# A change to a kernel

A Trainium2 kernel in raw Bass. Each change is traced through the code before it is run; then its result is given, and at the end why.

## The inputs

From the reference program:

~~~python
D_MODEL = 1024
BATCH = 1
SEQ = 256
DEPTH = 1
D_MIX = D_MODEL
D_CONV = D_MIX // 2
D_RET = D_MIX - D_CONV
N_RET_HEADS = 4
RET_HEAD_DIM = D_RET // N_RET_HEADS
CONV_WIDTH = 31
CHUNK = 128
D_FF = ((8 * D_MODEL // 3 + 255) // 256) * 256
D_PLE = 256
ROPE_BASE = 10000.0
EPS = 1e-6
D_IN = 2 * D_CONV + 4 * D_RET
GRID_W = 64
MEM_LEN = 256
HG_HEADS = 8
HG_DIM = 128
HG_WIDTH = HG_HEADS * HG_DIM
HG_CHUNK = 64
NA_HEADS = 8
NA_DIM = 64
NA_WIDTH = NA_HEADS * NA_DIM
NA_KH = 8
NA_KW = 16
CA_HEADS = 4
CA_DIM = 128
CA_WIDTH = CA_HEADS * CA_DIM
N_BRANCH = 3
D_FF_2 = 2816
CONV_W = 3
F_FLOOR = 1e-12
MASK_NEG = -1e30
IN_SIZES = (HG_WIDTH,) * 5 + (NA_WIDTH,) * 3 + (CA_WIDTH,) + (D_MODEL,) * N_BRANCH
IN_COLS = sum(IN_SIZES)
_drawn_inputs = setup_inputs
def setup_inputs(seed=0):
    out = dict(first_inputs(seed))
    for name, value in second_inputs(seed + 1).items():
        if name != "x":
            out[name + "_2"] = value
    return out
def setup_inputs(seed=0):
    import zlib
    import numpy as np
    out = dict(_drawn_inputs(seed))
    spreads = {}
    factors = {'mix_pre_norm': 4.206,
     'conv_dw_b': 4.367,
     'conv_ln_w': 7.924,
     'conv_ln_b': 8.0,
     'mix_post_norm': 7.139,
     'ffn_pre_norm': 7.204,
     'ffn_post_norm': 8.0,
     'ple_post_norm': 27.666,
     'norm_mix_2': 8.0,
     'hg_gnorm_2': 8.0,
     'na_rpb_2': 33.574,
     'mem_norm_2': 21.428,
     'norm_ffn_2': 19.438,
     'conv_b_2': 39.753,
     'norm_final_2': 21.562}
    for name, (base, spread) in spreads.items():
        noise = np.random.default_rng([zlib.crc32(name.encode()), seed]).standard_normal(out[name].shape)
        drawn = base * np.exp(spread * noise) if base else spread * noise
        out[name] = __import__('jax').numpy.asarray(drawn.astype(out[name].dtype))
    for name, factor in factors.items():
        out[name] = (out[name] * factor).astype(out[name].dtype)
    return out
~~~

## The kernel

This version passes the check below. Parts that the changes do not touch are left out, as marked.

~~~python
from contextlib import ExitStack
import numpy as np
import concourse.bass as bass
from concourse import mybir
P = 128
D = 1024
S = 256
KT = D // P
DC = 512
DFF = 2816
FT = DFF // P
CW = 31
# ... lines 13 to 17 left out
HG = 8
# ... lines 19 to 22 left out
UNITS = 4
UB = 8
SBUF_WORDS = 52912
ARENA_KIB = 84
PJ = 3
# ... lines 28 to 33 left out
STAGES = [
# ... lines 35 to 37 left out
    ("memk", 0, 2, 16, "act"), ("wout", 0, 1, 64, "acc"),
    ("proj", 0, 1, 0, "act"), ("wout_x", 0, 2, 0, "dve"), ("proj", 1, 2, 0, "act"), ("wout_x", 2, 2, 0, "dve"),
    ("proj", 3, 1, 0, "act"),
    ("ff", 0, 22, 16, "dve"), ("down", 0, 1, 8 * FT, "acc"), ("down_x", 0, 4, 0, "dve"),
# ... lines 42 to 54 stand in the diff
SUM_BANKS = (PJ, 2)
def filled_banks(n):
# ... lines 57 to 62 stand in the diff
    return (SUM_BANKS[j % 2],) if name in WIDE else filled_banks(n)
def earlier_fills(n):
    found = set()
    for b in filled_banks(n):
        before = [m for m in RING if m < n and b in filled_banks(m) + read_banks(m)]
        found.update(before[-1:])
    return sorted(found)
FIRST_BLOCK = [sum(f[2] for f in FILLS[:n]) for n in range(len(FILLS) + 1)]
NBLOCKS = FIRST_BLOCK[-1]
NSLOTS = NBLOCKS // 16
NUNITS = NBLOCKS // UB
_ENDS = sorted({FIRST_BLOCK[n + 1] for n in range(len(FILLS)) if FIRST_BLOCK[n + 1]} | {UB * (u + 1) for u in range(NUNITS)})
STEP = {end: n + 1 for n, end in enumerate(_ENDS)}
def fill_step(n):
    return STEP[FIRST_BLOCK[n + 1]]
def unit_step(u):
    return STEP[UB * (u + 1)]
_BUSY = [(INDEX[("hi", 0)], INDEX[("cq", 1)])]
_DVE_ONLY = [(INDEX[("conv", 0)], INDEX[("wout", 0)]),
# ... lines 82 to 89 stand in the diff
    if u == 0 or _within(u, _POOL_ONLY):
        return "pool"
    if _within(u, _DVE_ONLY):
# ... lines 93 to 95 left out
LO_ENGINE = [_lo_engine(u) for u in range(NUNITS)]
# ... lines 97 to 106 left out
GAINS = ("mix_pre", "mem", "mix_post", "ffn_pre", "ffn_post", "ple_post", "mix2", "ffn2", "final")
TOKEN_NORMS = [("mix_pre", 0), ("mix_pre", 1), ("mem", 0), ("mem", 1),
               ("mix_post", 0), ("ffn_pre", 0), ("mix_post", 1), ("ffn_pre", 1), ("ffn_post", 0), ("ffn_post", 1),
               ("ple_post", 0), ("ple_post", 1), ("mix2", 0), ("mix2", 1),
               ("ffn2", 0), ("ffn2", 1), ("final", 0), ("final", 1)]
# ... lines 112 to 118 stand in the diff
LEVELS = [1, 2, 4, 8, 16, 32, 64]
MASKED = 5
NCONST = NPARAM + MASKED * 32
def lo_count(u, who):
    return sum(1 for e in LO_ENGINE[:u + 1] if e == who)
def ahead_target(n):
    return min(NUNITS, FIRST_BLOCK[n] // UB + UNITS)
# ... lines 126 to 131 left out
def program(nc, x_tok, mem_tok, pt, wstream, wproj, vecs, gains, consts, rope_tab, decay_tab, rpb, out, toep, uconv):
    ctx = ExitStack()
    with ctx:
        def sb(name, shape):
            return ctx.enter_context(nc.sbuf_tensor(name, [P] + shape, F32))
        def sem(name):
            return ctx.enter_context(nc.semaphore(name))
        base = nc.sbuf_base
        fence = sb("fence", [SBUF_WORDS])
        top = [(base + 31) // 32 * 32]
        def place(name, shape, dt=F32, offset=None):
# ... lines 143 to 148 left out
        w_hi = place("w_hi", [UNITS, UB, P], R32)
        w_lo = place("w_lo", [UNITS, UB, P], R32)
        h_both = place("h", [KT, 2, S], R32)
# ... lines 152 to 161 left out
        part = place("part", [len(HALVED), 4])
# ... lines 163 to 166 left out
        gate_tmp = place("gate_tmp", [2, 2, S])
        prod_tmp = place("prod_tmp", [2, S])
# ... lines 169 to 172 left out
        def at(kib, name, *shape, dt=F32):
            assert 1024 * kib + 4 * np.prod(shape) <= 1024 * ARENA_KIB, name
            return place(name, list(shape), dt, offset=arena + int(1024 * kib))
# ... lines 176 to 188 left out
        mem_n = at(51, "mem_n", 2, KT, S, dt=R32)
        u4 = at(51, "u4", len(PACKED) * 4, UW)
        w_conv = at(67, "w_conv", len(PACKED), 4 * PACKS, 32)
        mem = at(25, "mem", 2, D)
# ... lines 193 to 207 left out
        k_mix = [gate_tmp[:].rearrange("p a b s -> p (a b) s"),
                 at(80, "k_mix", 4, S)[:]]
        v_na = at(72, "v_na", 2, DC)
        q_ca = at(76, "q_ca", CA, S)
        toep_t = at(0, "toep_t", NA, 6 * 64)
# ... lines 213 to 219 stand in the diff
        probs_t = at(52, "probs_t", 2, 2 * S)
        o_na = at(56, "o_na", 2, 4, S, dt=R32)
        o_ca = at(64, "o_ca", 2, 4, S, dt=R32)
        ksum = sq
        gate_hg = sq
        q_s = y
        q_na, k_na = y[:, 0:4], y[:, 4:8]
# ... lines 227 to 232 stand in the diff
        acc = ctx.enter_context(nc.psum_tensor("acc", [P, 2, D], F32))
        acc4 = acc[:].rearrange("p t (b a s) -> p (t b) a s", b=2, a=2)
# ... lines 235 to 243 left out
        hi_ready = sem("hi_ready")
        lo_ready = {"dve": sem("lo_ready_dve"), "pool": sem("lo_ready_pool")}
        pe_step = sem("pe_step")
# ... lines 247 to 264 left out
        proj_done = sem("proj_done")
        hg_hi = sem("hg_hi")
# ... lines 267 to 273 stand in the diff
        stat_done = sem("stat_done")
        root_done = sem("root_done")
# ... lines 276 to 312 left out
        hg_root = sem("hg_root")
# ... lines 314 to 324 left out
        turned = sem("turned")
        pt_ready = sem("pt_ready")
# ... lines 327 to 333 stand in the diff
        dve_chain = sem("dve_chain")
        act_chain = sem("act_chain")
# ... lines 336 to 344 left out
        def fi(name, j=0):
            return INDEX[(name, j)]
        def bank(name, j):
            b = read_banks(fi(name, j))[0]
            return acc4[:, b - PJ - 1] if b > PJ else ring[:, b]
        def wide(name, j):
            a, b = filled_banks(fi(name, j))
            return acc4[:, 2:4] if a == 6 else ring[:, a:b + 1]
        def wait_summed(eng, name, j):
            eng.wait_ge(summed, WIDE_FILLS.index((name, j)) + 1)
        def flat(b):
# ... lines 356 to 371 stand in the diff
            return (freed_count(fi(name, j), "dve") - 1) % 2
        def wait_gate_slot(eng, name, j):
            d = freed_count(fi(name, j), "dve") - 1
            if d >= 2:
                eng.wait_ge(freed["dve"], d - 1)
        def wait_read(eng, name, j):
            n = fi(name, j)
            eng.wait_ge(freed[FILLS[n][3]], freed_count(n, FILLS[n][3]))
# ... lines 380 to 388 left out
        SIDE_FILLS = [(name, j) for name, j, _, _ in FILLS if name in ("hi", "hg", "nq", "nk", "nv", "cq")]
        LEVEL_AFTER = {1: 0, 3: 1, 5: 2, 7: 3, 9: 4, 11: 5, 12: 6}
# ... lines 391 to 397 stand in the diff
        def unit_of_raw(u):
            return raw[:, (u // 2) % RAW, UB * (u % 2):UB * (u % 2) + UB]
        def as_f32(v):
            return v.bitcast(F32)
        def partners(first, b):
# ... lines 403 to 407 left out
        def _(sp):
            def load_row(name):
                row = bass.AP(tensor=gains.tensor, offset=gains.offset + GAINS.index(name) * D, ap=[[0, P], [1, D]])
                sp.dma_start(gain[name][:], row).then_inc(load_gain[name], 16)
            row = bass.AP(tensor=gains.tensor, offset=gains.offset + GAINS.index("mix_pre") * D, ap=[[D, 1], [1, D]])
            sp.dma_start(pre_row[0:1], row).then_inc(load_gain["mix_pre"], 16)
            sp.dma_start(x[:, 0], x_tok[:, 0]).then_inc(load_x[0], 16)
            sp.dma_start(con[:, 0:P], consts[:, 0:P]).then_inc(load_ident, 16)
            sp.dma_start(x[:, 1], x_tok[:, 1]).then_inc(load_x[1], 16)
            for n in range(NSLOTS):
                if n >= RAW:
                    for who in ("dve", "pool"):
# ... lines 420 to 426 stand in the diff
                        for hd in range(NA):
                            off = (hd * 15 + 5 - half) * P
                            src = bass.AP(tensor=toep.tensor, offset=toep.offset + off, ap=[[1, 64], [P, 6], [1, 64]])
                            sp.dma_start(toep_t[64 * half:64 * half + 64, hd].rearrange("p (d c) -> p d c", c=64),
                                         src).then_inc(toep_load, 16)
                sp.dma_start(raw[:, n % RAW], wstream[n]).then_inc(slot_ready[n % RAW], 16)
                if n == 0:
                    sp.dma_start(vec[:], vecs).then_inc(load_params, 16)
                    sp.dma_start(con[:, P:NPARAM], consts[:, P:NPARAM]).then_inc(load_params, 16)
                if n == 1:
                    sp.dma_start(mem[:], mem_tok).then_inc(load_mem, 16)
                    load_row("mem")
                if n == 6:
                    sp.dma_start(rope[:], rope_tab).then_inc(load_side, 16)
                    sp.dma_start(decay[:], decay_tab).then_inc(load_side, 16)
                    sp.dma_start(con[:, NPARAM:], consts[:, NPARAM:]).then_inc(load_side, 16)
                if n == 8:
                    sp.wait_ge(pad_ready, 2)
                    sp.wait_ge(freed["dve"], freed_count(fi("conv", 3), "dve"))
                    rows = bass.AP(tensor=uconv.tensor, offset=uconv.offset,
                                   ap=[[CW + 1 + S, P], [P * (CW + 1 + S), len(PACKED)], [1, CW + 1 + S]])
                    sp.dma_start(rows, conv_in[:, PACKED[0]:PACKED[0] + len(PACKED)]).then_inc(conv_stored, 16)
                if n == 9:
                    sp.wait_ge(conv_stored, 16)
                    for a in range(TAPS):
                        rows = bass.AP(tensor=uconv.tensor, offset=uconv.offset + a,
                                       ap=[[CW + 1 + S, 32], [32 * (CW + 1 + S), len(PACKED) * 4], [1, UW]])
                        sp.dma_start(u4[32 * a:32 * a + 32], rows).then_inc(conv_loaded, 16)
                if n == FIRST_BLOCK[fi("wout")] // 16 + 2:
                    sp.wait_ge(sc_done, SC_RO + RET)
                    sp.dma_start(p_in[:], pt).then_inc(load_ple, 16)
                    sp.dma_start(w_ple[:], wproj).then_inc(load_ple, 16)
                if n == FIRST_BLOCK[fi("wout")] // 16 + 3:
                    sp.wait_ge(packed_conv, len(PACKED))
                    load_row("mix_post")
                    load_row("ffn_pre")
                if n == FIRST_BLOCK[fi("ff", 4)] // 16:
                    sp.wait_ge(pe_step, fill_step(fi("ff", 0)))
                    load_row("ffn_post")
# ... lines 466 to 472 stand in the diff
                    load_row("final")
            for p in range(3):
                tt, half = divmod(p, 2)
                sp.wait_ge(out_ready, p + 1 if p < 2 else 4)
                sp.dma_start(out[:, tt, 512 * half:512 * half + 512], y_tok[:, tt, 512 * half:512 * half + 512]
                             ).then_inc(stored, 16)
            sp.wait_ge(stored, 64)
        @block.gpsimd
        def _(pool):
            chain = [0]
            def link(ins):
                chain[0] += 1
                ins.then_inc(pool_chain, 1)
                return chain[0]
            nc.gpsimd.memset(conv_in[:, :, 0:CW - 1], 0.0).then_inc(pad_ready, 1)
            nc.gpsimd.memset(conv_in[:, :, CW - 1 + S:], 0.0).then_inc(pad_ready, 1)
            nc.gpsimd.memset(prod_tmp[:, 0, 0:P], 0.0).then_inc(zero_ready, 1)
            pool.wait_ge(zero_ready, 1)
            pool.dma_start(toep, prod_tmp[0:NA * 15, 0, 0:P]).then_inc(toep_zero, 16)
# ... lines 492 to 494 left out
            def feed(target):
                for u in range(fed[0], target):
                    if LO_ENGINE[u] == "pool":
                        pool.wait_ge(hi_ready, u + 1)
                        nc.gpsimd.tensor_tensor(w_lo[:, u % UNITS], unit_of_raw(u), as_f32(w_hi[:, u % UNITS]),
                                                ALU.subtract).then_inc(lo_ready["pool"], 1)
                fed[0] = max(fed[0], target)
# ... lines 502 to 505 left out
            for i in range(len(PACKED)):
                c = VEC["dw_p"] + i * 4 * PACKS
# ... lines 508 to 517 stand in the diff
                a = link(nc.gpsimd.affine_select(out=lo, in_=lo, compare_op=ALU.is_ge, fill=-1e30, base=55,
                                                 pattern=[[0, NA * 6], [-1, 48]], channel_multiplier=-1))
                pool.wait_ge(pool_chain, a)
                nc.gpsimd.affine_select(out=hi, in_=hi, compare_op=ALU.is_ge, fill=-1e30, base=-56,
# ... lines 522 to 531 left out
        def _(act):
            A = nc.scalar.activation
            chain = [0]
            fed = [0]
            def feed(target):
                for u in range(fed[0], target):
                    if u % 2 == 0:
                        act.wait_ge(slot_ready[(u // 2) % RAW], 16 * (u // 2 // RAW + 1))
                    if u >= UNITS:
                        act.wait_ge(pe_step, unit_step(u - UNITS))
                    nc.scalar.copy(w_hi[:, u % UNITS], unit_of_raw(u)).then_inc(hi_ready, 1)
                fed[0] = max(fed[0], target)
# ... lines 544 to 573 left out
            def turned_hi(stage, k):
                act.wait_ge(t_turned, 4 * TURNS.index(stage) + k + 1)
                nc.scalar.copy(turned_h(stage, k, 0), turned_bank(stage, k)).then_inc(t_hi, 1)
# ... lines 577 to 587 left out
            def level_keys(i):
                b = LEVELS[i]
                act.wait_ge(level_ready, i + 1)
                for half in range(2):
                    dst = k_mix[half].rearrange("p a s -> p (a s)").rearrange("p (n two b) -> p n two b", two=2, b=b)
                    nc.scalar.copy(dst, partners(k_f[:, 4 * half:4 * half + 4], b)).then_inc(mix_keys, 1)
            def wait_fill(name, j, behind=True):
                n = fi(name, j)
                side = n - fi("hi", 0)
                if LEVEL_AFTER.get(side, MASKED) < MASKED:
                    level_keys(LEVEL_AFTER[side])
                feed(split_target(n))
                act.wait_ge(pe_step, fill_step(n))
                if behind:
                    feed(behind_target(n))
            def copy_fill(name, j, dst, func=None, view=None):
                wait_fill(name, j)
                src = bank(name, j)[:]
# ... lines 606 to 756 left out
            def spread_far(i):
                b = LEVELS[i]
                act.wait_ge(sc_done, SC_LEVEL + 1 + i + 1)
                banks = [sc[2]] if b == 32 else [sc[3], sc[0]]
                heads = HG // len(banks)
                for n, bank_ in enumerate(banks):
                    for lo in range(0, P, b):
                        shift = b if lo % (2 * b) == 0 else -b
                        ins = nc.scalar.copy(near(lo, b, shift)[:, heads * n:heads * n + heads],
# ... lines 766 to 783 left out
            for e, (name, j) in enumerate(SIDE_FILLS):
                if (name, j) == ("nq", 0):
                    prime(ACT.Sqrt)
                if name in ("hi", "nv"):
                    dst = (v_hg if name == "hi" else v_na)[:, :, 256 * j:256 * j + 256]
# ... lines 789 to 805 left out
            def att_exp(a):
                act.wait_ge(logits_ready, a + 1)
                for t in range(2):
                    if HEADS[a][0] == "na":
                        src, scale = probs[:, a % 2, t * S:t * S + S], 1.0
                    else:
                        src, scale = sc[a % 2][:, t * S:t * S + S], float(P) ** -0.5
                    ins = A(probs[:, a % 2, t * S:t * S + S], src, ACT.Exp, bias=soft[:, a % 2, 0, t:t + 1],
                            scale=scale, accum_out=soft[:, a % 2, 1, t:t + 1])
                ins.then_inc(exp_ready, 1)
            def att_turn(a):
# ... lines 817 to 819 left out
                nc.scalar.copy(probs_t[:, a % 2], sc[2][:]).then_inc(pt_ready, 1)
            def att_out(a):
                kind, i = HEADS[a]
# ... lines 823 to 825 left out
                if kind == "ca":
                    nc.scalar.copy(o_ca[:, 0, i], sc[3][:, 0:S]).then_inc(o_att, 1)
                else:
                    nc.scalar.copy(o_na[:, 0, i // 2], sc[3][:, 0:S]).then_inc(o_att, 1)
            def att_slot(i):
                if i < NHEADS:
                    att_exp(i)
                if 1 <= i <= NHEADS:
# ... lines 834 to 850 stand in the diff
            x_squares("wout2", "ffn2", 0)
            x_half_squares("wout2", 0)
            turned_hi("wout2", 0)
            x_half_squares("wout2", 1)
# ... lines 855 to 859 left out
            for j in range(24):
                if j < 22:
# ... lines 862 to 865 left out
                    for i in range(2):
                        ins = A(gate_tmp[:, j % 2, i], bank("up", j)[:, i], ACT.Identity,
                                bias=col("conv_b", 22 * i + j), scale=col("conv_w", 44 + 22 * i + j))
                    ins.then_inc(up_lin, 1)
# ... lines 870 to 888 left out
        def _(dve):
            V = nc.vector
            chain = [0]
            def link(ins):
                chain[0] += 1
                ins.then_inc(dve_chain, 1)
                return chain[0]
            def after(n):
                dve.wait_ge(dve_chain, n)
# ... lines 898 to 904 left out
            def feed(target):
                for u in range(fed[0], target):
                    if LO_ENGINE[u] == "dve":
                        dve.wait_ge(hi_ready, u + 1)
                        V.tensor_tensor(w_lo[:, u % UNITS], unit_of_raw(u), as_f32(w_hi[:, u % UNITS]),
                                        ALU.subtract).then_inc(lo_ready["dve"], 1)
                fed[0] = max(fed[0], target)
            def feed_fill(name, j):
                feed(split_target(fi(name, j)))
            def feed_behind(name, j):
                feed(behind_target(fi(name, j)))
# ... lines 916 to 944 left out
            def half_summed(stage, half):
# ... lines 946 to 951 left out
                scale = 0.5 if stage == "wout2" else 1.0
# ... lines 953 to 958 left out
            def turned_lo(stage, k):
                dve.wait_ge(t_hi, 4 * TURNS.index(stage) + k + 1)
                V.tensor_tensor(turned_h(stage, k, 1), turned_bank(stage, k), as_f32(turned_h(stage, k, 0)),
                                ALU.subtract).then_inc(freed["dve"], 1)
            def wait_gate(count):
                dve.wait_ge(gate_done, count)
# ... lines 965 to 1163 left out
            for d, (stage, f, k, q) in enumerate((("hff", f_f, k_f, q_f), ("hfb", f_b, k_b, q_b))):
                for j in range(4):
# ... lines 1166 to 1183 left out
                    ins = V.tensor_tensor(q[:, two], q_s[:, two], f[:, two], ALU.mult)
            ins.then_inc(level_ready, 1)
            dve.wait_ge(level_ready, 1)
            def masks(i):
# ... lines 1188 to 1194 left out
                src = level_bank(i).rearrange("p (a c) -> p a c", c=32)
                V.copy_predicated(st_near, m, src).then_inc(st_mask, 1)
            def grow(i):
# ... lines 1198 to 1201 left out
                nb = HG * S // (2 * b)
# ... lines 1203 to 1239 left out
            def att_logits(a):
                par = a % 2
                dve.wait_ge(scored, a + 1)
                if a == CA:
                    dve.wait_ge(toep_sel, 2)
                if a >= 2:
                    dve.wait_ge(turned, a - 1)
                if HEADS[a][0] == "na":
                    for t in range(2):
                        d0 = (3 - 2 * t - 1) * 64
                        rows = lambda v: v.rearrange("p (r c) -> p r c", c=64)
                        n = link(V.scalar_tensor_tensor(out=rows(probs[:, par, t * S:t * S + S]),
                                                        in0=rows(sc[par][:, t * S:t * S + S]), scalar=64.0 ** -0.5,
                                                        in1=rows(toep_t[:, HEADS[a][1], d0:d0 + S])[:, :, ::-1],
                                                        op0=ALU.mult, op1=ALU.add))
                    after(n)
                    src, scale = probs[:, par], -1.0
                else:
                    src, scale = sc[par][:], -float(P) ** -0.5
                n = link(V.tensor_reduce(soft[:, par, 0], src.rearrange("p (t j) -> p t j", t=2), AX.X, ALU.max))
                after(n)
                V.tensor_scalar(soft[:, par, 0], soft[:, par, 0], scale, None, ALU.mult).then_inc(logits_ready, 1)
            def att_norm(a):
                par = a % 2
                dve.wait_ge(exp_ready, a + 1)
                after(link(V.reciprocal(soft[:, par, 2], soft[:, par, 1])))
                for t in range(2):
                    ins = V.tensor_scalar(probs[:, par, t * S:t * S + S], probs[:, par, t * S:t * S + S],
                                          soft[:, par, 2, t:t + 1], None, ALU.mult)
                ins.then_inc(p_ready, 1)
            def att_lo(a):
                kind, i = HEADS[a]
                if kind == "na" and i % 2 == 0:
                    return
                n = i if kind == "ca" else CA + i // 2
# ... lines 1275 to 1318 stand in the diff
                wait_sum(dve, "wout2", tt)
                V.scalar_tensor_tensor(out=x[:, tt], in0=acc[:, tt], scalar=0.5, in1=x[:, tt], op0=ALU.mult,
                                       op1=ALU.add).then_inc(x_ready, 1)
# ... lines 1322 to 1326 left out
            half_eps("wout2")
# ... lines 1328 to 1333 left out
            for j in range(24):
                if j < 22:
# ... lines 1336 to 1344 left out
                    for i in range(2):
# ... lines 1346 to 1349 left out
                        ins = V.scalar_tensor_tensor(out=t[:, 0:S - 1], in0=b[:, i, 1:S], scalar=col("conv_w", 88 + ct),
# ... lines 1351 to 1380 left out
        def _(pe):
            mm = nc.tensor.matmul
            at_block = [0]
            PASSES = ((0, 0), (0, 1), (1, 0))
            def take(count=1):
                b = at_block[0]
                at_block[0] += count
                u = b // UB
                if b % UB == 0:
                    pe.wait_ge(lo_ready[LO_ENGINE[u]], lo_count(u, LO_ENGINE[u]))
                if count == 1:
                    return [w[:, u % UNITS, b % UB] for w in (w_hi, w_lo)]
                return [w[:, u % UNITS, b % UB:b % UB + count].rearrange("p a b -> p (a b)") for w in (w_hi, w_lo)]
            def step(ins, end):
                if end in STEP:
                    ins.then_inc(pe_step, 1)
            def open_fill(name, j):
                n = fi(name, j)
                for m in earlier_fills(n):
                    if name in WIDE and FILLS[m][0] == name:
                        wait_summed(pe, *FILLS[m][:2])
                    else:
                        pe.wait_ge(freed[FILLS[m][3]], freed_count(m, FILLS[m][3]))
                assert at_block[0] == FIRST_BLOCK[n] or FILLS[n][2] == 0
                return wide(name, j) if name in WIDE else bank(name, j)
            def tile_out(dst, src, kts=KT, ready=None, turn=0):
                for n in range(kts):
                    kt = (n + turn) % kts
                    w = take()
                    if ready is not None:
                        ready(n)
                    for i, (a, b) in enumerate(PASSES):
                        last = mm(dst, w[a], src[:, b, kt], start=n == 0 and i == 0, stop=n == kts - 1 and i == 2)
                    step(last, at_block[0])
            def first_pair(name, j, stage):
                b = open_fill(name, j)
                for i in range(2):
                    u = at_block[0] // UB
                    at_block[0] += UB
                    for n, (w, part_of) in enumerate(((w_hi, 0), (w_lo, 0), (w_hi, 1))):
                        if n == 0:
                            pe.wait_ge(hi_ready, u + 1)
                        if n == 1:
                            pe.wait_ge(lo_ready[LO_ENGINE[u]], lo_count(u, LO_ENGINE[u]))
                        for kt in range(KT):
                            if i == 0 and n == 0 and kt % 4 == 0:
                                pe.wait_ge(t_hi, 4 * TURNS.index(stage) + 3 + kt // 4)
                            if i == 0 and n == 2 and kt % 4 == 0:
                                wait_turned(stage, 2 + kt // 4)
                            last = mm(b[:, i], w[:, u % UNITS, kt], h[:, part_of, kt], start=n == 0 and kt == 0,
                                      stop=n == 2 and kt == KT - 1)
                    step(last, at_block[0])
            def wide_pair(name, j, ready=None):
# ... lines 1434 to 1446 stand in the diff
                for tt in range(2):
                    c = slice(tt * P, tt * P + P)
                    for half in range(2):
# ... lines 1450 to 1452 left out
                        for i in range(2):
                            u = first + i
                            if tt == 0 and half == 0:
                                pe.wait_ge(hi_ready, u + 1)
# ... lines 1457 to 1459 left out
                for i in range(2):
                    u = first + i
                    pe.wait_ge(lo_ready[LO_ENGINE[u]], lo_count(u, LO_ENGINE[u]))
# ... lines 1463 to 1483 left out
            def wait_turned(name, k):
                pe.wait_ge(freed["dve"], freed_count(fi(name + "_x", k), "dve"))
            def h_turned(name):
                def ready(kt):
                    if kt % 4 == 0:
                        wait_turned(name, 2 + kt // 4)
# ... lines 1490 to 1498 stand in the diff
                    t = (4 * q + c) * P
                    last = nc.tensor.transpose(b[:, c * P:c * P + P], src[:, tt, t:t + P], mat("ident"))
                last.then_inc(t_turned, 1)
            def stream(name, src, kts, ready, head=0, tail=4, ahead_of=None):
                first = first_unit(name)
# ... lines 1504 to 1509 left out
                for place_in_order, (i, tts) in enumerate(order):
# ... lines 1511 to 1514 left out
                    if 0 in tts:
                        pe.wait_ge(lo_ready[LO_ENGINE[u]], lo_count(u, LO_ENGINE[u]))
# ... lines 1517 to 1645 left out
                def ready(i, tt):
                    if i == 0 and tt == 1:
                        wait_summed(pe, wide_name, 20)
                    if tt == 0:
                        pe.wait_ge(ff_ready, first + i + 1)
# ... lines 1651 to 1761 left out
            def att_scores(a):
                kind, i = HEADS[a]
# ... lines 1764 to 1793 left out
            def att_values(a):
                kind, i = HEADS[a]
                if kind == "na":
# ... lines 1797 to 1799 left out
                    pe.wait_ge(att_ready, CA + i // 2)
# ... lines 1801 to 1809 left out
                if i:
                    pe.wait_ge(att_ready, i)
# ... lines 1812 to 1816 left out
            def att_slot(i):
                if i < NHEADS:
                    att_scores(i)
                if 1 <= i <= NHEADS:
# ... lines 1821 to 1841 stand in the diff
                turn("wout2", 3, y_tok)
            turn("wout2", 0, y_tok)
            turn("wout2", 1, y_tok)
# ... lines 1845 to 1849 left out
def host_layout(inputs):
    f = np.float32
    def blocks(w, cols):
        k = w.shape[0] // P
        return [[w[kt * P:(kt + 1) * P, m * P:(m + 1) * P] for kt in range(k)] for m in cols]
    def token_blocks(w, pairs):
# ... lines 1856 to 1861 stand in the diff
    def vecs(a, tiles):
        return np.asarray(a, f).reshape(-1, tiles, P).transpose(2, 0, 1).reshape(P, -1)
    g = {k: np.asarray(v) for k, v in inputs.items()}
    w_in, w_in2 = g["w_in"][0], g["w_in_2"][0]
    stream = []
    def add(*tiles):
        for t in tiles:
            stream.extend(t)
# ... lines 1870 to 1879 left out
    add(*row_blocks(g["w_ffn_down"][0]))
    add(*row_blocks(g["w_ple_gate"][0]))
    add(*token_blocks(w_kv, (2, 3)))
    b = blocks(w_in2, range(80))
# ... lines 1884 to 1892 stand in the diff
        add(u[j], u[FT + j])
    add(*row_blocks(g["w_down_2"][0]))
# ... lines 1895 to 1908 left out
    con.append(np.tile(np.eye(32, dtype=f), (4, 1)))
# ... lines 1910 to 1913 left out
    half = P // 2
# ... lines 1915 to 1940 left out
def kernel(**inputs):
# ... lines 1942 to 1947 left out
    toep = nc.dram_tensor("toep", (NA * 15, P), F32, kind="Internal").ap()
# ... lines 1949 to 1953 left out
~~~

## The check

Each version is built for the chip and then run in the instruction-level simulator with its race detector on. The run must end, and the outputs must be finite and agree with the reference within bounds. A version can fail by a data race, a semaphore race, a deadlock, NaN or inf, wrong values, a read of memory that it has not written, or a refusal by the build. The simulator fills memory that was never written with NaN and refuses most reads of bytes that still belong to an earlier tile.

## Change 1, to the kernel above

~~~diff
--- before.py
+++ after.py
@@ -42,13 +42,19 @@
     ("ple", 0, 1, 64, "acc"), ("memv", 0, 2, 16, "act"), ("ple_x", 0, 4, 0, "dve"),
     ("hq", 0, 4, 16, "act"), ("hff", 0, 4, 16, "act"), ("hfb", 0, 4, 16, "act"), ("hi", 0, 4, 16, "act"),
     ("hg", 0, 4, 16, "act"), ("nq", 0, 2, 16, "act"), ("nk", 0, 2, 16, "act"), ("nv", 0, 2, 16, "act"),
-    ("cq", 0, 2, 16, "act"), ("mhg", 0, 8, 16, "dve"), ("mca", 0, 8, 12, "dve"), ("mna", 0, 8, 12, "dve"),
+    ("cq", 0, 2, 16, "act"), ("ghg", 0, 1, 32, "act"), ("ohg", 0, 1, 32, "dve"),
+    ("ghg", 1, 1, 32, "act"), ("ohg", 1, 1, 32, "dve"), ("gca", 0, 1, 32, "act"), ("oca", 0, 1, 16, "dve"),
+    ("gca", 1, 1, 32, "act"), ("oca", 1, 1, 16, "dve"), ("gna", 0, 1, 32, "act"), ("ona", 0, 1, 16, "dve"),
+    ("gna", 1, 1, 32, "act"), ("merged_x", 0, 2, 0, "dve"), ("ona", 1, 1, 16, "dve"), ("merged_x", 2, 2, 0, "dve"),
     ("wout2", 0, 1, 64, "acc"), ("wout2_x", 0, 4, 0, "dve"), ("up", 0, 22, 16, "dve"),
     ("down2", 0, 1, 8 * FT, "acc"),
 ]
 FILLS = [(name, j, nb, who) for name, first, n, nb, who in STAGES for j in range(first, first + n)]
 RING = [n for n, f in enumerate(FILLS) if f[3] != "acc"]
 INDEX = {(name, j): n for n, (name, j, _, _) in enumerate(FILLS)}
+MERGES = ("hg", "ca", "na")
+ROW_BANKS = {"g": (0, 1), "o": (PJ - 1, PJ)}
+MERGED_BANKS = (PJ + 1, PJ + 2, 0, 1)
 WIDE = ("ff", "up")
 WIDE_FILLS = [(name, j) for name, j, _, _ in FILLS if name in WIDE]
 WIDE_BANKS = ((6, 7), (0, 1))
@@ -57,6 +63,10 @@
     name, j = FILLS[n][:2]
     if name in WIDE:
         return WIDE_BANKS[j % 2]
+    if name[1:] in MERGES and name[0] in ROW_BANKS:
+        return ROW_BANKS[name[0]]
+    if name == "merged_x":
+        return (MERGED_BANKS[j],)
     return (PJ + 1 + j,) if name == "ple_x" else (RING.index(n) % PJ,)
 def read_banks(n):
     name, j = FILLS[n][:2]
@@ -82,8 +92,8 @@
              (INDEX[("ff", 0)], INDEX[("ff", 1)]),
              (INDEX[("ple", 0)], INDEX[("cq", 1)]),
              (INDEX[("up", 0)], INDEX[("up", 1)])]
-_POOL_ONLY = [(INDEX[("mhg", 0)], INDEX[("mhg", 1)]),
-              (INDEX[("mca", 0)], INDEX[("mna", 7)])]
+_POOL_ONLY = [(INDEX[("ghg", 0)], INDEX[("ghg", 0)]),
+              (INDEX[("gca", 0)], INDEX[("ona", 1)])]
 def _within(u, ranges):
     return any(FIRST_BLOCK[a] <= UB * u < FIRST_BLOCK[b + 1] for a, b in ranges)
 def _lo_engine(u):
@@ -112,7 +122,7 @@
 NORM = {key: n for n, key in enumerate(TOKEN_NORMS)}
 SUMS = ("wout", "down", "ple", "wout2", "down2")
 NORMED = ("first", "mem", "wout", "ple", "wout2")
-TURNS = ("first", "mem", "wout", "down", "ple", "wout2")
+TURNS = ("first", "mem", "wout", "down", "ple", "merged", "wout2")
 HALVED = ("wout2", "down2")
 CONST = {"ident": 0, "m512": P, "m128": 2 * P, "eye": 3 * P, "mask": 3 * P + 32}
 NPARAM = 3 * P + 32
@@ -213,7 +223,7 @@
         st_near = prod_tmp[:].rearrange("p a (n c) -> p (a n) c", c=32)
         o_hg = at(16, "o_hg", HG, S)
         hg_sq = at(24, "hg_sq", HG, S)
-        merged = at(24, "merged", KT, S)
+        merged = at(24, "merged", 2, D)
         o_hg_s = at(32, "o_hg_s", 2, HG, S, dt=R32)
         merged_s = at(32, "merged_s", 2, KT, S, dt=R32)
         probs = at(48, "probs", 2, 2 * S)
@@ -227,6 +237,7 @@
         y_tok = y[:].rearrange("p a s -> p (a s)").rearrange("p (t d) -> p t d", t=2)
         q_tok = sq[:].rearrange("p a s -> p (a s)").rearrange("p (t d) -> p t d", t=2)
         squares = gate_tmp[:].rearrange("p a b s -> p (a b s)")
+        row_gate = gate_tmp[:].rearrange("p a b s -> p a (b s)")
         ring = ctx.enter_context(nc.psum_tensor("ring", [P, PJ + 1, 2, S], F32))
         pj = [ring[:, i] for i in range(PJ)]
         st = ring[:, PJ].rearrange("p a s -> p (a s)")
@@ -267,7 +278,6 @@
         hg_split = sem("hg_split")
         att_ready = sem("att_ready")
         merge_full = sem("merge_full")
-        merge_hi = sem("merge_hi")
         freed = {"act": sem("freed_act"), "dve": sem("freed_dve")}
         gate_done = sem("gate_done")
         sq_ready = sem("sq_ready")
@@ -327,7 +337,6 @@
         scored = sem("scored")
         pv_done = sem("pv_done")
         o_att = sem("o_att")
-        merge_ready = sem("merge_ready")
         up_lin = sem("up_lin")
         up_conv = sem("up_conv")
         gelu_done = sem("gelu_done")
@@ -356,16 +365,22 @@
             return b[:].rearrange("p a s -> p (a s)")
         def first_unit(name):
             return FIRST_BLOCK[fi(name)] // UB
-        def end_unit(name):
-            return FIRST_BLOCK[fi(name) + 1] // UB
+        def end_unit(name, j=0):
+            return FIRST_BLOCK[fi(name, j) + 1] // UB
         def wait_sum(eng, name, tt):
             if tt == 0:
                 eng.wait_ge(acc_done, SUMS.index(name) + 1)
             else:
                 eng.wait_ge(pe_step, unit_step(end_unit(name) - 1))
+        def turned_part(name, k):
+            first, second = divmod(k, 2)
+            return (second, first) if name == "merged" else (first, second)
+        def row_banks(name, j):
+            return [flat(ring[:, b]) for b in filled_banks(fi(name, j))]
         def turned_h(name, k, part):
-            tt, q = divmod(k, 2)
-            return (mem_n if name == "mem" else h)[:, part, 4 * q:4 * q + 4, tt * P:tt * P + P]
+            tt, q = turned_part(name, k)
+            whole = {"mem": mem_n, "merged": merged_s}.get(name, h)
+            return whole[:, part, 4 * q:4 * q + 4, tt * P:tt * P + P]
         def turned_bank(name, k):
             return flat(bank(name + "_x", k)).rearrange("p (c t) -> p c t", t=P)
         def gate_slot(name, j):
@@ -391,7 +406,13 @@
         DIAGONAL_AFTER, CROSS_AFTER = 0, 13
         HEADS = [("ca", i) for i in range(CA)] + [("na", i) for i in range(NA)]
         NHEADS = len(HEADS)
-        MERGE_FILLS = [(name, j) for name, j, _, _ in FILLS if name in ("mhg", "mna", "mca")]
+        MERGE_UNIT = first_unit("ghg")
+        MERGE_SLOTS = (end_unit("ona") - MERGE_UNIT) // 2
+        ENDS_AT = {((FIRST_BLOCK[n + 1]) // UB - MERGE_UNIT) // 2 - 1: (name, j) for n, (name, j, nb, _) in enumerate(FILLS)
+                   if nb and name[1:] in MERGES}
+        TURN_SLOT = MERGE_SLOTS - 2
+        def slot_unit(s):
+            return MERGE_UNIT + 2 * s
         def spread_root(g):
             banks = acc[:, g % 2].rearrange("p (b c) -> p b c", b=2)
             return banks[:, :, g // 2 * S:g // 2 * S + S]
@@ -420,7 +441,7 @@
                         c = lo_count(2 * (n - RAW) + 1, who)
                         if c:
                             sp.wait_ge(lo_ready[who], c)
-                if n == FIRST_BLOCK[fi("mhg", 1)] // 16:
+                if n == FIRST_BLOCK[fi("ghg")] // 16 + 1:
                     sp.wait_ge(toep_row, 16)
                     sp.wait_ge(level_ready, 1 + len(LEVELS))
                     for half in range(2):
@@ -466,7 +487,7 @@
                     load_row("ple_post")
                     load_row("mix2")
                 if n == FIRST_BLOCK[fi("wout2")] // 16:
-                    sp.wait_ge(pe_step, fill_step(fi("mca", 3)))
+                    sp.wait_ge(pe_step, fill_step(fi("oca")))
                     load_row("ffn2")
                 if n == FIRST_BLOCK[fi("up", 4)] // 16:
                     sp.wait_ge(pe_step, fill_step(fi("up", 0)))
@@ -508,10 +529,10 @@
                 taps = vec[:, c:c + 4 * PACKS].unsqueeze(2).to_broadcast([P, 4 * PACKS, 32])
                 eye = con[:, CONST["eye"]:CONST["eye"] + 32].unsqueeze(1).to_broadcast([P, 4 * PACKS, 32])
                 nc.gpsimd.tensor_tensor(w_conv[:, i], eye, taps, ALU.mult).then_inc(w_conv_ready, 1)
-            feed(ahead_target(fi("mhg", 1)))
+            feed(slot_unit(1) + UNITS)
             pool.wait_ge(toep_load, 16 * 2 * NA)
             for half in range(2):
-                feed(ahead_target(fi("mhg", 1 + 2 * half)))
+                feed(slot_unit(1 + 2 * half) + UNITS)
                 pool.wait_ge(lo_ready["pool"], lo_count(fed[0] - 1, "pool"))
                 v = toep_t[64 * half:64 * half + 64].rearrange("p a (d c) -> p (a d) c", c=64)
                 lo, hi = v[:, :, 16:64], v[:, :, 0:48]
@@ -834,17 +855,23 @@
                     att_turn(i - 1)
                 if 2 <= i < NHEADS + 2:
                     att_out(i - 2)
-            def merge_split(j):
-                act.wait_ge(merge_full, j + 1)
-                nc.scalar.copy(merged_s[:, 0, j], merged[:, j]).then_inc(merge_hi, 1)
-            for i, (name, j) in enumerate(MERGE_FILLS):
-                wait_fill(name, j)
-                wait_gate_slot(act, name, j)
-                A(gate_tmp[:, gate_slot(name, j), 0], bank(name, j)[:, 0], ACT.Tanh, scale=0.5).then_inc(gate_done, 1)
-                if i >= 17:
-                    merge_split(i - 17)
-                att_slot(i)
-            merge_split(7)
+            for s in range(MERGE_SLOTS):
+                feed(slot_unit(s) + UNITS + 1)
+                act.wait_ge(pe_step, unit_step(slot_unit(s) + 1))
+                feed(slot_unit(s) + UNITS + 2)
+                if s == TURN_SLOT + 1:
+                    turned_hi("merged", 0)
+                    turned_hi("merged", 1)
+                name, j = ENDS_AT.get(s, ("", 0))
+                if name[:1] == "g":
+                    if s > 1:
+                        wait_read(act, *ENDS_AT[s - (4 if name == "ghg" or (name, j) == ("gca", 0) else 3)])
+                    for tt, src in enumerate(row_banks(name, j)):
+                        ins = A(row_gate[:, tt], src, ACT.Tanh, scale=0.5)
+                    ins.then_inc(freed["act"], 1)
+                att_slot(s)
+            turned_hi("merged", 2)
+            turned_hi("merged", 3)
             prime(ACT.Sqrt)
             feed(end_unit("wout2"))
             feed_next("wout2", 1)
@@ -1275,44 +1302,49 @@
                 o, t = (o_ca, i) if kind == "ca" else (o_na, i // 2)
                 dve.wait_ge(o_att, n + 1)
                 V.tensor_tensor(o[:, 1, t], sc[3][:, 0:S], as_f32(o[:, 0, t]), ALU.subtract).then_inc(att_ready, 1)
-            def merge_lo(j):
-                dve.wait_ge(merge_hi, j + 1)
-                V.tensor_tensor(merged_s[:, 1, j], merged[:, j], as_f32(merged_s[:, 0, j]), ALU.subtract
-                                ).then_inc(merge_ready, 1)
             added = {}
-            for i, (name, j) in enumerate(MERGE_FILLS):
-                gates[0] += 1
-                if i < NHEADS:
-                    att_logits(i)
-                feed_behind(name, j)
-                wait_gate(gates[0])
-                yv = bank(name, j)[:, 1]
-                gv = gate_tmp[:, gate_slot(name, j), 0]
-                if name == "mhg":
-                    V.scalar_tensor_tensor(out=merged[:, j], in0=gv, scalar=1.0, in1=yv, op0=ALU.add,
-                                           op1=ALU.mult).then_inc(freed["dve"], 1)
-                else:
-                    if i - 2 >= 16:
-                        dve.wait_ge(merge_full, i - 2 - 16 + 1)
-                    elif i - 2 >= 8:
-                        after(added[i - 2])
-                    V.scalar_tensor_tensor(out=prod_tmp[:, i % 2], in0=gv, scalar=1.0, in1=yv, op0=ALU.add,
-                                           op1=ALU.mult).then_inc(freed["dve"], 1)
-                    wait_read(dve, name, j)
-                    if name == "mna":
-                        after(added[i - 8])
-                    ins = V.tensor_tensor(merged[:, j], merged[:, j], prod_tmp[:, i % 2], ALU.add)
-                    if name == "mna":
+            def merge_products(kind, j):
+                c = slice(512 * j, 512 * j + 512)
+                wait_read(dve, "g" + kind, j)
+                dve.wait_ge(pe_step, fill_step(fi("o" + kind, j)))
+                products = []
+                for tt, src in enumerate(row_banks("o" + kind, j)):
+                    dst = merged if kind == "hg" else q_tok
+                    if kind == "na":
+                        after(added["ca", j, tt])
+                    ins = V.scalar_tensor_tensor(out=dst[:, tt, c], in0=row_gate[:, tt], scalar=1.0, in1=src,
+                                                 op0=ALU.add, op1=ALU.mult)
+                    if tt == 0:
+                        products.append(link(ins))
+                ins.then_inc(freed["dve"], 1)
+                if kind == "hg":
+                    return
+                for tt in range(2):
+                    if tt:
+                        wait_read(dve, "o" + kind, j)
+                    else:
+                        after(products[0])
+                    ins = V.tensor_tensor(merged[:, tt, c], merged[:, tt, c], q_tok[:, tt, c], ALU.add)
+                    if kind == "na":
                         ins.then_inc(merge_full, 1)
                     else:
-                        added[i] = link(ins)
-                if i < NHEADS:
-                    att_norm(i)
-                if 2 <= i < NHEADS + 2:
-                    att_lo(i - 2)
-                if i >= 17:
-                    merge_lo(i - 17)
-            merge_lo(7)
+                        added[kind, j, tt] = link(ins)
+            for s in range(MERGE_SLOTS):
+                if s < NHEADS:
+                    att_logits(s)
+                feed(slot_unit(s) + UNITS + 2)
+                if s == TURN_SLOT + 1:
+                    turned_lo("merged", 0)
+                    turned_lo("merged", 1)
+                name, j = ENDS_AT.get(s, ("", 0))
+                if name[:1] == "o":
+                    merge_products(name[1:], j)
+                if s < NHEADS:
+                    att_norm(s)
+                if 2 <= s < NHEADS + 2:
+                    att_lo(s - 2)
+            turned_lo("merged", 2)
+            turned_lo("merged", 3)
             feed(end_unit("wout2"))
             wait_gain("ffn2")
             def half_added(tt):
@@ -1434,13 +1466,18 @@
                 b = open_fill(name, j)
                 for i in range(2):
                     both = b[:, i].rearrange("p a s -> p (a s)")
+                    u = at_block[0] // UB
+                    at_block[0] += UB
+                    pe.wait_ge(hi_ready, u + 1)
                     for kt in range(KT):
-                        w = take()
-                        if i == 0 and j == 0:
+                        if i == 0 and j == 0 and ready is not None:
                             ready(kt)
-                        mm(both, w[0], h_both[:, kt].rearrange("p a s -> p (a s)"), start=kt == 0, stop=False)
-                        last = mm(b[:, i, 0], w[1], h[:, 0, kt], start=False, stop=kt == KT - 1)
-                        step(last, at_block[0])
+                        mm(both, w_hi[:, u % UNITS, kt], h_both[:, kt].rearrange("p a s -> p (a s)"),
+                           start=kt == 0, stop=False)
+                    pe.wait_ge(lo_ready[LO_ENGINE[u]], lo_count(u, LO_ENGINE[u]))
+                    for kt in range(KT):
+                        last = mm(b[:, i, 0], w_lo[:, u % UNITS, kt], h[:, 0, kt], start=False, stop=kt == KT - 1)
+                    step(last, at_block[0])
             def split_pair(name, stage, turns):
                 b = open_fill(name, 0)
                 first = at_block[0] // UB
@@ -1490,9 +1527,11 @@
                 return ready
             def turn(name, k, src):
                 b = flat(open_fill(name + "_x", k))
-                tt, q = divmod(k, 2)
+                tt, q = turned_part(name, k)
                 if name in NORMED:
                     pe.wait_ge(t_full, 4 * NORMED.index(name) + k + 1)
+                elif name == "merged":
+                    pe.wait_ge(merge_full, k + 1)
                 else:
                     pe.wait_ge(x_ready, 2 * SUMS.index(name) + tt + 1)
                 for c in range(4):
@@ -1821,21 +1860,46 @@
                     att_transpose(i - 1)
                 if 2 <= i < NHEADS + 2:
                     att_values(i - 2)
-            for i, (name, j) in enumerate(MERGE_FILLS):
-                b = open_fill(name, j)
-                tile_out(b[:, 0], h)
-                if name == "mhg":
-                    tile_out(b[:, 1], o_hg_s, ready=lambda kt: pe.wait_ge(hg_split, kt // 2 + 1))
-                elif name == "mca":
-                    pe.wait_ge(att_ready, 4)
-                    tile_out(b[:, 1], o_ca, 4)
-                else:
-                    pe.wait_ge(att_ready, 8)
-                    tile_out(b[:, 1], o_na, 4)
-                att_slot(i)
+            def merge_rows(name, j, src, kts, ready=None):
+                banks = row_banks(name, j)
+                open_fill(name, j)
+                for kt in range(kts):
+                    u, c = at_block[0] // UB, 4 * (kt % 2)
+                    if c == 0:
+                        pe.wait_ge(lo_ready[LO_ENGINE[u]], lo_count(u, LO_ENGINE[u]))
+                    if ready is not None:
+                        ready(kt)
+                    for tt in range(2):
+                        for part, w in ((0, w_hi), (0, w_lo), (1, w_hi)):
+                            last = mm(banks[tt], src[:, part, kt, tt * P:tt * P + P],
+                                      w[:, u % UNITS, c:c + 4].rearrange("p a b -> p (a b)"),
+                                      start=kt == 0 and part == 0 and w is w_hi, stop=kt == kts - 1 and part == 1)
+                    if c:
+                        at_block[0] += UB
+                        step(last, at_block[0])
+                    if kt % 4 == 3:
+                        s = (at_block[0] // UB - MERGE_UNIT) // 2 - 1
+                        if s == TURN_SLOT:
+                            turn("merged", 0, merged)
+                            turn("merged", 1, merged)
+                        att_slot(s)
+            pe.wait_ge(hg_root, 1)
+            for j in range(2):
+                merge_rows("ghg", j, h, KT)
+                merge_rows("ohg", j, o_hg_s, KT, lambda kt: pe.wait_ge(hg_split, kt // 2 + 1))
+            for j in range(2):
+                merge_rows("gca", j, h, KT)
+                pe.wait_ge(att_ready, 4)
+                merge_rows("oca", j, o_ca, 4)
+            for j in range(2):
+                merge_rows("gna", j, h, KT)
+                pe.wait_ge(att_ready, 8)
+                merge_rows("ona", j, o_na, 4)
+            turn("merged", 2, merged)
+            turn("merged", 3, merged)
             def merged_kt(i, tt):
-                if tt == 0:
-                    pe.wait_ge(merge_ready, i + 1)
+                if i % 4 == 0:
+                    wait_turned("merged", 2 * (i // 4) + tt)
             stream("wout2", lambda b, i, tt: merged_s[:, b, i, tt * P:tt * P + P], KT, merged_kt)
             def far_turns():
                 turn("wout2", 2, y_tok)
@@ -1856,6 +1920,8 @@
         k = w.shape[0] // P
         return [[w[kt * P:(kt + 1) * P, m * P:(m + 1) * P] for kt in range(k) for m in (2 * q, 2 * q + 1)]
                 for q in pairs]
+    def quarter_rows(w, first):
+        return [[w[kt * P:(kt + 1) * P, m * P:(m + 1) * P] for m in range(first, first + 4)] for kt in range(w.shape[0] // P)]
     def row_blocks(w, turn=0):
         k = w.shape[0] // P
         return [[w[kt * P:(kt + 1) * P, m * P:(m + 1) * P] for m in range(8)] for kt in [(n + turn) % k for n in range(k)]]
@@ -1884,9 +1950,8 @@
     add(*b[0:8], *b[16:32], *token_blocks(w_in2, range(4, 8)), *b[32:40], *b[40:48],
         *token_blocks(w_in2, (24, 25)), *b[52:56])
     for base, w in ((56, g["w_hg_o_2"][0]), (72, g["w_ca_o_2"][0]), (64, g["w_na_o_2"][0])):
-        o = blocks(w, range(8))
-        for j in range(8):
-            add(b[base + j], o[j])
+        for j in range(2):
+            add(*quarter_rows(w_in2, base + 4 * j), *quarter_rows(w, 4 * j))
     add(*row_blocks(g["w_out_2"][0]))
     u = blocks(g["w_up_2"][0], range(2 * FT))
     for j in range(FT):
~~~

### Trace

1. The diff, hunk by hunk.
 - STAGES: the `mhg`/`mca`/`mna` tiles become `ghg`, `ohg`, `gca`, `oca`, `gna`, `ona`, j = 0 and 1, plus four `merged_x` transposes.
 - Banks: `g` fills use (0,1), `o` fills (2,3), `merged_x` uses (4,5,0,1).
 - `_POOL_ONLY`, `TURNS`: new names, "merged" added.
 - `merged` becomes [2, D] at KiB 24; `row_gate` is a view of `gate_tmp`.
 - Semaphores `merge_hi` and `merge_ready` go.
 - `end_unit` gains `j=0`; `turned_part`, `row_banks`, `turned_h` are added or changed.
 - `MERGE_UNIT`, `MERGE_SLOTS`, `ENDS_AT`, `TURN_SLOT`, `slot_unit` are added.
 - SP and Pool: the trigger points take the new names.
 - ACT, DVE, PE: the merge loops are rewritten by slot.
 - `wide_pair`: within each unit all high matmuls come before the low ones.
 - `host_layout`: `quarter_rows` packs the new stream.

2. Stream shape. `quarter_rows(w, first)` yields four 128-column blocks per kt. For 1024 rows this is 8·4 = 32 blocks, for 512 rows 16, as STAGES says. The host loop order hg, ca, na with gate then output for each j matches the fill order. This closes.

3. Slots by hand. A slot is two units, 16 blocks. Relative to `MERGE_UNIT`, the fills end in these slots: ghg0 1, ohg0 3, ghg1 5, ohg1 7, gca0 9, oca0 10, gca1 12, oca1 13, gna0 15, ona0 16, gna1 18, ona1 19. The whole merge has 20 slots. `merged_x` takes no blocks and is excluded from `ENDS_AT` by `nb`.

4. Does the loop bound equal 20? The line is `MERGE_SLOTS = (end_unit("ona") - MERGE_UNIT) // 2`, and the helper is `def end_unit(name, j=0): return FIRST_BLOCK[fi(name, j) + 1] // UB`. No j is passed, so the end is that of ona 0. That is slot 16 inclusive, 34 units after `MERGE_UNIT`, so `MERGE_SLOTS` = 17 and `TURN_SLOT` = 15. The last three slots lie outside the ACT and DVE loops.

5. PE against `TURN_SLOT` = 15. In `merge_rows("gna", 0, h, KT)` the slot expression runs at kt 3 and kt 7. At kt 3 the relative unit is 30, so s = 14. At kt 7 it is 32, so s = 15 and the branch is taken: `turn("merged", 0, merged)`. Inside `turn`, `elif name == "merged": pe.wait_ge(merge_full, k + 1)` requires `merge_full` >= 1 at this point.

6. Who raises `merge_full`? The one increment in the rewritten DVE code is `if kind == "na": ins.then_inc(merge_full, 1)` in `merge_products`; the removed `mna` loop held the former one. The first na call is for `ENDS_AT[16]` = ("ona", 0). That call executes `dve.wait_ge(pe_step, fill_step(fi("o" + kind, j)))`, the step at the end of ona 0, before its products. PE issues ona 0 only after `merge_rows("gna", 0, ...)` returns, which is after the blocked `turn`.

7. Could anything else release this? DVE at s = 16 equals `TURN_SLOT + 1`, so it first runs `turned_lo("merged", 0)`, which waits `t_hi`. ACT supplies that after its own slot-16 wait, `act.wait_ge(pe_step, unit_step(slot_unit(s) + 1))`, followed by `t_turned`. Both come from PE beyond the blocked wait. Pool does not raise `merge_full` in its printed lines. The PE queue cannot go past its own wait, so the cycle PE → DVE → PE stands whatever the timing.

8. Does PE get that far? First trip: `pe.wait_ge(hg_root, 1)`, then ghg0 in banks 0,1, stepped at slots 0 and 1. ACT at s = 1 finds ("ghg", 0) and makes two Tanh writes; the second raises `freed["act"]`. DVE at s = 3 waits for that and for the step of ohg0, then multiplies. Middle trip: ghg1 opens after ghg0 has been freed by ACT, and ohg1 after ohg0 by DVE. oca needs `att_ready` 4, met by `att_lo(3)` in DVE slot 5, before oca0 opens after slot 9. Nothing printed stops PE before slot 15, although the bodies of `att_scores` and `att_values` are partly left out.

9. Would the end matter if the turn were passed? ACT would never reach s = 18, nor DVE s = 19, so the products of ona1 would never be made. `turn("merged", 2, merged)` needs `merge_full` >= 3, while ona0 raises it only to 2. That is a second endless wait from the same bound.

10. `row_gate` is a single buffer. Is ACT's overwrite ordered after DVE's read? The guard is `wait_read(act, *ENDS_AT[s - (4 if ... else 3)])`. For ghg1, 5-4 = 1 gives ghg0; for gca0, 9-4 = 5 gives ghg1; gca1 maps to gca0 and gna0 to gca1. Each is a `g` fill freed by ACT itself, so this does not wait for DVE. Through slot 12, `att_exp` waits `logits_ready` from a DVE instruction queued after the earlier product, which gives some order. At s = 15 the attention heads are finished (NHEADS = 12), and no printed wait leads from DVE's oca1 products at s = 13 to ACT's Tanh for gna0. A race report there is possible, since the step of slot 15 is issued before the blocked turn; in time the two accesses lie about two slots apart.

11. `merged` in [2, D] takes 8 KiB from KiB 24 to 32, the same bytes as [KT, S]. `merged_s` starts at 32. `turned_part` swaps tt and q for "merged", so k = 0,1 are q = 0 with tt 0,1, matching the first half of the columns and `merged_kt`'s `2 * (i // 4) + tt`. This is consistent.

12. `wide_pair`: `both` starts at kt = 0 over the whole bank and the low matmuls add to its first half with `start=False`. By the Trainium skill's PSUM page, a matmul without first_mm adds where the written bit is set, so the later low pass accumulates properly. `hi_ready` and `lo_ready` precede their reads.

13. Weighing. The wait at PE slot 15 for `merge_full` >= 1 cannot be met on any schedule, because its producer needs slot 16 from PE. The `row_gate` ordering at slot 15 is a weaker rival that a detector may report just before. The run is expected to stop with PE, ACT and DVE waiting on each other.

Verdict before the run: it deadlocks (chance of passing: 3 in 100).

### Result

The version failed with a data race.

~~~text
RaceCondition: Single-core race (core 0)
WRITE(gate_tmp_64) without proper synchronization with prior op READ(gate_tmp_64) which is DVE instruction #546, but this WRITE is only synchronized with DVE instructions through #545.
Prior Instruction I-3441 : DVE TensorScalarPtr wait:S[pe_step]>=198 out=[dt.float32@sq_55_set+512:[[2048, 128], [1, 512]]] in=[dt.float32@gate_tmp_64_set:[[1024, 128], [1, 512]], 1, dt.float32@ring_set+1024:[[2048, 128], [1, 512]]] op0=AluOpType.add reverse0=False op1=AluOpType.mult reverse1=False apply_transpose=False is_tensor_scalar_addr=False is_scalar_tensor_tensor=True is_tensor_tensor_scan=False negate_second_output=False  update:S[dve_chain]++1
Current Instruction I-1918 : ACT Activation wait:S[freed_act]>=48 out=[dt.float32@gate_tmp_64_set:[[1024, 128], [1, 512]]] in=[dt.float32@ring_set:[[2048, 128], [1, 512]], 0, 0.5, 0] func=ActivationFunctionType.Tanh 
~~~

## Trying a fix

Step 10 names it. READ #546, writing `sq_55` at 512 from `ring` at 1024, is the first `oca` 1 product; the ACT WRITE is `gna` 0's first Tanh, whose `freed_act` >= 48 orders no DVE read. The `end_unit("ona")` bound of step 4 needs mending too.

~~~diff
--- before.py
+++ after.py
@@ -408,5 +408,5 @@
         NHEADS = len(HEADS)
         MERGE_UNIT = first_unit("ghg")
-        MERGE_SLOTS = (end_unit("ona") - MERGE_UNIT) // 2
+        MERGE_SLOTS = (end_unit("ona", 1) - MERGE_UNIT) // 2
         ENDS_AT = {((FIRST_BLOCK[n + 1]) // UB - MERGE_UNIT) // 2 - 1: (name, j) for n, (name, j, nb, _) in enumerate(FILLS)
                    if nb and name[1:] in MERGES}
@@ -866,5 +866,5 @@
                 if name[:1] == "g":
                     if s > 1:
-                        wait_read(act, *ENDS_AT[s - (4 if name == "ghg" or (name, j) == ("gca", 0) else 3)])
+                        wait_read(act, *ENDS_AT[s - 2])
                     for tt, src in enumerate(row_banks(name, j)):
                         ins = A(row_gate[:, tt], src, ACT.Tanh, scale=0.5)
~~~

Gate slots 5, 9, 12, 15 and 18 minus 2 give output slots 3, 7, 10, 13 and 16, so each Tanh follows DVE's reads of the old gate. The bound becomes 20 and the turn slot 18, after `ona` 0 raises `merge_full` to 2 in slot 16. Each new wait looks back two slots, so no cycle appears. The left-out `stream` and Pool lines are the remaining risk. Chance of passing: 85 in 100.

The patched version passed the check.

The pass confirms that the two edits together suffice; neither was run alone, and the patched version was not run on a chip. The patch cures the race: each later gate Tanh now waits for the products that read the old gate. It gives up only a possible overlap of the first token half's Tanh with DVE's second product, since `freed["dve"]` rises after both. The row-wise merge stays whole.

## Why change 1 failed

The rule, from the code: `row_gate` is one buffer, so a Tanh must be ordered after the products that read the previous gate. Before the change `wait_gate_slot` waited on `freed["dve"]`, and the gates alternated between two slots of `gate_tmp`. The new guard named gate fills, which ACT frees itself.

The second fault's rule: the slot loops must reach the end of the last output fill, and PE may wait to turn `merged` only after it has issued the matmuls that the awaited product reads.

On a chip nothing orders the pair, and the Trainium skill's architecture page calls unsynchronised access a real hazard. An actual overlap needs DVE about two slots late (not run), but the hang would stop the chip regardless.

The trace in hindsight. Step 10 reached the right pair, then closed with "A race report there is possible" and "in time the two accesses lie about two slots apart". Distance in time was weighed as if it mattered to the detector. The message shows the detector asks for an ordering chain, and the step had already found none. Step 13 then ranked "a weaker rival" below the hang.

Order of events was printed: `step(last, at_block[0])` for slot 15 precedes `turn("merged", 0, merged)`. So ACT's `unit_step` wait passes and its Tanh issues even while PE blocks. The race therefore comes before the simulator can find the run stuck.

Steps 4 to 9 derive a genuine hang from 17 slots instead of 20 (not run, since the race stopped the run). The patched version removes it together with the race, so its pass does not show the hang by itself. Step 9 names the wrong second wait: with 17 slots the printed ACT loop feeds only the first 38 units of the merge, so PE would stop at the `lo_ready` wait of `ona` 1's first unit and never reach `turn("merged", 2, merged)`.

To carry over. When a double buffer becomes a single one, check that the writer is ordered after the reader, by a wait on the reader's semaphore or by a chain of waits through other instructions. Treat a pair of compute instructions on two engines that has no such chain, and that the run reaches, as a certain report however far apart in time. Against a hang, ask which instruction issues first.
